# A change to a kernel

A Trainium2 kernel in raw Bass. Each change is traced through the code before it is run; then its result is given, and at the end why.

## The inputs

From the reference program:

~~~python
D_MODEL = 1024
BATCH = 1
SEQ = 1024
DEPTH = 1
PLE_DIM = 256
D_RG = D_MODEL // 2
RG_BLOCKS = 8
RG_BLOCK = D_RG // RG_BLOCKS
CONV_WIDTH = 4
RG_C = 8.0
D_HG = D_MODEL // 2
HG_HEAD_DIM = 128
HG_HEADS = D_HG // HG_HEAD_DIM
HG_CHUNK = 64
D_MIX = D_RG + D_HG
D_IN = 2 * D_RG + 4 * D_HG
EPS = 1e-6
DEPTH_2 = 2
CHUNK = 64
Q_BLOCK = 128
N_A = DEPTH_2 // 2
N_B = DEPTH_2 - N_A
ALPHA = (2.0 * DEPTH_2) ** 0.25
BETA = (8.0 * DEPTH_2) ** -0.25
A_HEAD_DIM = 64
A_HEADS = D_MODEL // A_HEAD_DIM
LORA_W = 64
LORA_A = 64
LORA_G = 128
GN_EPS = 64e-5
B_HEAD_DIM = 64
B_HEADS = D_MODEL // (2 * B_HEAD_DIM)
SUBLN_EPS = 1e-5
REL_BUCKETS = 32
REL_MAX_DIST = 128
D_FF = 4 * D_MODEL
LN_EPS = 1e-5
_drawn_inputs = setup_inputs
def setup_inputs(seed=0):
    out = dict(first_inputs(seed))
    for name, value in second_inputs(seed + 1).items():
        if name != "x":
            out[name + "_2"] = value
    return out
def setup_inputs(seed=0):
    import zlib
    import numpy as np
    out = dict(_drawn_inputs(seed))
    spreads = {}
    factors = {'rg_ba': 8.0,
     'rg_bx': 7.06,
     'hg_lb': 8.0,
     'ple_norm_w': 3.186,
     'b_ple_gate': 3.121,
     'a_w1_2': 8.0,
     'a_w2_2': 8.0,
     'a_a0_2': 7.095,
     'a_k_k_2': 6.255,
     'a_k_a_2': 5.414,
     'a_lnx_g_2': 5.913,
     'a_lnx_b_2': 8.0,
     'b_subln_g_2': 5.21}
    for name, (base, spread) in spreads.items():
        noise = np.random.default_rng([zlib.crc32(name.encode()), seed]).standard_normal(out[name].shape)
        drawn = base * np.exp(spread * noise) if base else spread * noise
        out[name] = __import__('jax').numpy.asarray(drawn.astype(out[name].dtype))
    for name, factor in factors.items():
        out[name] = (out[name] * factor).astype(out[name].dtype)
    return out
~~~

## The kernel

This version passes the check below. Parts that the changes do not touch are left out, as marked.

~~~python
import math
from contextlib import ExitStack
import numpy as np
import concourse.bass as bass
from concourse import mybir
F32, F32R = mybir.dt.float32, mybir.dt.float32r
ALU = mybir.AluOpType
ACT = mybir.ActivationFunctionType
P = 128
T = 1024
D = 1024
KT = D // P
TT = T // P
# ... lines 14 to 17 left out
C = 64
# ... lines 19 to 24 left out
HEAD = 64
HEADS_A = D // HEAD
HEADS_B = D // (2 * HEAD)
# ... lines 28 to 30 left out
LINE = T + P
# ... lines 32 to 43 left out
PAIR = (slice(0, HEAD), slice(HEAD, P))
CONST_AT = {name: sum(n for _, n in CONSTS[:i]) for i, (name, _) in enumerate(CONSTS)}
NCONST = sum(n for _, n in CONSTS)
class Sig:
    def __init__(self, k, name, step=1):
        self.sem, self.step, self.n, self.at = k.ctx.enter_context(k.nc.semaphore(name)), step, 0, {}
        self.k = k
        k.sigs.append(self)
    def mark(self, key):
        self.n += self.step
        assert self.k.counted or key not in self.at, key
        self.at[key] = self.n
        return self.sem, self.step
    def __call__(self, key):
        return self.sem, (self.at[key] if self.k.counted else self.at.get(key, 0))
# ... lines 59 to 61 left out
        self.read = [Sig(k, f"{name}{i}_read") for i in range(len(views))]
# ... lines 63 to 76 left out
    def view(self, key):
        return self.views[self.slot[key]]
    def mark(self, key, i=0):
        return self.read[self.slot[key]].mark((key, i))
    def done(self, key):
        return self.read[self.slot[key]].sem, self.until[key]
# ... lines 83 to 86 left out
        self.do, self.past = do, {}
    def wait_ge(self, sem, value):
        if self.past.get(sem.name, 0) < value:
            self.past[sem.name] = value
            self.do.wait_ge(sem, value)
class Counting:
    def then_inc(self, sem, n):
        return self
    def wait_ge(self, sem, value):
        return self
# ... lines 97 to 100 left out
    def activation(self, *a, **k):
        return self
    def copy(self, *a, **k):
        return self
    def tensor_copy(self, *a, **k):
        return self
    def tensor_tensor(self, *a, **k):
        return self
    def tensor_scalar(self, *a, **k):
        return self
    def scalar_tensor_tensor(self, *a, **k):
        return self
# ... lines 113 to 122 left out
    def dma_start(self, *a, **k):
        return self
# ... lines 125 to 128 left out
def tiles(v, n):
    return v.rearrange("p (k n) -> p k n", n=n)
# ... lines 131 to 144 left out
    done = [0] * len(sides)
    for at in range(1, steps + 1):
# ... lines 147 to 155 left out
    steps = 1
    def tensor(self, pe):
        return iter(())
    def vector(self, ve):
        return iter(())
# ... lines 161 to 169 left out
        self.steps = sum(p.steps for p in phases)
# ... lines 171 to 173 left out
    def vector(self, ve):
        for p in self.phases:
            yield from padded(p.vector(ve), p.steps)
# ... lines 177 to 189 left out
class Core:
    def __init__(self, nc, ctx, a, out_t):
        self.nc, self.ctx, self.out_t, self.a = nc, ctx, out_t, a
        self.sigs, self.slots, self.counted = [], [], False
        def sb(name, words):
            return ctx.enter_context(nc.sbuf_tensor(name, [P, words], F32))
        self.x_t = tiles(sb("x_t", KT * T)[:, :], T)
# ... lines 197 to 205 left out
        self.own = 2 * KT * T
        w_at = 4 * KT * T
        named = {}
        def words_at(word, words, dtype=F32):
            name = f"arena_{dtype.name}_{word}_{words}"
            if name not in named:
                named[name] = nc.alloc_sbuf_tensor_at(name, [P, words], dtype, offset=arena + 4 * word)
            return named[name][:, :]
        self.words_at = words_at
# ... lines 215 to 219 left out
        self.mm = Sig(self, "matmuls")
# ... lines 221 to 225 left out
        self.weights = Weights(self, *[[words_at(w_at + i * WBLK, WBLK, dtype) for i in places]
                                       for places, dtype in ((range(4), F32), (range(4, 8), F32R), (range(4), F32R))])
        self.norm_on_scalar = Sig(self, "norm_on_scalar")
        self.norm_on_vector = Sig(self, "norm_on_vector")
        self.high, self.low_v, self.low_p = Sig(self, "parts_high"), Sig(self, "parts_low_v"), Sig(self, "parts_low_p")
# ... lines 231 to 237 left out
    def area(self, at, n, k=None):
        v = self.words_at(at, n)
        return v if k is None else tiles(v, n // k)
# ... lines 241 to 248 left out
    def dram(self, name, shape):
        return self.nc.dram_tensor(name, shape, F32, kind="Internal").ap()
class Weights:
# ... lines 252 to 254 left out
        self.high, self.low = Sig(k, "weights_high"), Sig(k, "weights_low")
        self.blocks, self.before, self.used_by = [], {}, {}
# ... lines 257 to 259 left out
    def add(self, blocks, before=()):
# ... lines 261 to 275 left out
    def fetch(self, sp, b):
        for i in self.ahead(self.fetched, b, 3):
            if i >= self.n:
                sp.wait_ge(*self.k.mm(self.used_by.get(i - self.n)))
            for over in self.before.get(i, ()):
                sp.wait_ge(*over())
            sp.do.dma_start(self.whole(i), self.blocks[i]).then_inc(*self.block_in[i % self.n].mark(i))
            self.fetched = i + 1
# ... lines 284 to 288 left out
    def lower(self, po, b):
        for i in self.ahead(self.low_up_to, b, 2):
            high, low = self.split(i)
# ... lines 292 to 294 left out
class Product:
    def __init__(self, k, name, blocks, ready, h=None, src=None, kt=KT, ntile=1, before=(), again=None, marks=1):
# ... lines 297 to 303 left out
    def done(self, n):
        return self.k.mm((self.name, self.h, n))
    def over(self):
        return self.done(self.n - 1)
    def view(self, n, h=None):
        unit = self.k.units.view(self.key(n))
        if self.h is not None:
            return unit[:, half(n % 2)]
        return unit if h is None else unit[:, half(h)]
    def mark(self, n, i=0):
        return self.k.units.mark(self.key(n), i if self.h is None else n % 2)
    def read(self, n, i=-1):
        sem, until = self.k.units.done(self.key(n))
        if self.h is None:
            return sem, until if i < 0 else until - self.marks + 1 + i
        return sem, until - (n % 2 == 0 and n < self.n - 1)
    def unit_read(self, n):
        return self.k.units.done(self.key(n))
    def block(self, n):
        return self.first + n // self.ntile
    def tensor(self, pe, n):
# ... lines 325 to 330 left out
        high, low = (tiles(part, self.ntile * P) for part in w.split(b))
# ... lines 332 to 343 left out
class Norm(Phase):
# ... lines 345 to 351 left out
    def parts(self, i):
# ... lines 353 to 402 left out
    steps = 2 + KT
# ... lines 404 to 417 left out
    def vector(self, ve):
        k, name = self.k, self.name
        rstd = k.norm_unit.view((name, "sums"))
        self.inverse(ve, rstd, EPS)
        yield
        yield
        ve.wait_ge(*k.mm((name, "spread")))
        for i in range(KT):
            out = self.x(i) if self.to_x else self.pieces[i % 2]
            if not self.to_x and i >= 2:
                ve.wait_ge(*self.part_ready(i - 2)[0])
            ve.do.scalar_tensor_tensor(out=out, in0=self.x(i), scalar=k.col(self.weight, i), in1=rstd[:, 0:HALF], op0=ALU.mult,
                                       op1=ALU.mult).then_inc(
                *(k.norm_unit.mark((name, "sums")) if i == KT - 1 else k.norm_on_vector.mark((name, "scaled", i))))
            if not self.to_x and i % 2 == 0:
                self.lower(ve, k.low_v, i, out)
            yield
# ... lines 435 to 453 left out
    steps = 1 + KT + 2 + 2 + KT
    def __init__(self, k, name, h, which, acc, work, src, acc_ready, area_free, parts_free=(), split=True):
        super().__init__(k, name, h, acc, work, area_free, parts_free)
        self.which, self.src, self.acc_ready, self.split = which, src, acc_ready, split
# ... lines 458 to 539 left out
        k, x = self.k, tiles(self.k.a["x_t"], T)
# ... lines 541 to 553 left out
    def vector(self, ve):
        ve.wait_ge(*self.k.consts("vec"))
        yield
class Collect(Phase):
    steps = KT
# ... lines 559 to 565 left out
    def vector(self, ve):
        for i in range(KT):
            self.norm.add(ve, i)
            yield
class InProj:
    def __init__(self, k):
# ... lines 572 to 577 left out
        blocks = each(k.a["w_in"])
# ... lines 579 to 587 left out
    steps = KT
    def __init__(self, proj, h):
        self.k, self.proj, self.h, self.product = proj.k, proj, h, proj.by_half[h]
# ... lines 591 to 611 left out
    steps = 4 * JT
    def __init__(self, proj):
        self.k, self.proj, self.product = proj.k, proj, proj.rest
# ... lines 615 to 651 left out
    def vector(self, ve):
        k = self.k
        for j in range(JT):
            yield
        for j in range(JT):
            ve.wait_ge(*self.product.done(JT + j))
            ve.do.tensor_copy(self.proj.f[:, j, :], self.product.view(JT + j)).then_inc(*self.product.mark(JT + j))
            yield
        yield
        for j in range(JT):
            ve.wait_ge(*k.mm(("v_turned", j)))
            ve.do.tensor_copy(self.proj.v_tok[:, :, j * P:(j + 1) * P], tiles(k.units.view(("v_turned", j)), P)).then_inc(
                *k.units.mark(("v_turned", j)))
            yield
# ... lines 666 to 675 left out
        self.on_vector, self.on_scalar = Sig(k, "small_on_vector"), Sig(k, "small_on_scalar")
# ... lines 677 to 704 left out
        ve.do.scalar_tensor_tensor(out=y, in0=poly, scalar=2.0, in1=y, op0=ALU.mult, op1=ALU.add).then_inc(*v.mark("softplus"))
# ... lines 706 to 721 left out
        ac.do.activation(self.z, self.z, ACT.Exp, scale=-1.0).then_inc(*self.on_scalar.mark("z"))
# ... lines 723 to 726 left out
        self.k, self.proj, self.small = k, proj, small
        self.gates = k.tmp.rearrange("p (w j n) -> p w j n", w=2, j=JT)
        self.gate_r, self.gate_i, self.decay, self.mult, self.conv = (k.area(i * T, T) for i in range(8, 13))
        self.on_vector, self.on_scalar = Sig(k, "rg_on_vector"), Sig(k, "rg_on_scalar")
# ... lines 731 to 817 left out
class Hgrn2:
    def __init__(self, k, proj, small):
        self.k, self.proj, self.small = k, proj, small
# ... lines 821 to 823 left out
        self.on_vector, self.on_scalar = Sig(k, "hg_on_vector"), Sig(k, "hg_on_scalar")
# ... lines 825 to 828 left out
    def tensor(self, pe):
        k, v, a = self.k, self.on_vector, self.on_scalar
        pair = lambda x, t: x[:, t * P:(t + 1) * P]
# ... lines 832 to 985 left out
        self.proj = proj
# ... lines 987 to 998 left out
    def vector(self, ve):
        ve.wait_ge(*self.proj.rest.over())
        ve.wait_ge(*self.k.reset_in("reset"))
        self.small.vector(ve)
        by_turns(self.hg.vector(ve), self.rg.vector(ve))
        yield
# ... lines 1005 to 1009 left out
class Out:
    def __init__(self, k, proj, branches):
        self.k, self.branches = k, branches
        at = k.own + KT * T
# ... lines 1014 to 1040 left out
        k, x = self.k, tiles(self.k.a["x_t"], T)
# ... lines 1042 to 1048 left out
    steps = KT
# ... lines 1050 to 1063 left out
    def vector(self, ve):
        for i in range(KT):
            if i % 3 != 2:
                self.lower(ve, self.k.low_v, i)
            yield
# ... lines 1069 to 1074 left out
    steps = KT
    def __init__(self, out, h):
        self.k, self.out, self.h, self.product, self.norm = out.k, out, h, out.out[h], out.norm[h]
# ... lines 1078 to 1085 left out
    def vector(self, ve):
        k = self.k
        for n in range(KT):
            x = self.norm.x(n)
            ve.wait_ge(*self.product.done(n))
            ve.wait_ge(*k.tile_in[self.h][n]("again"))
            ve.do.tensor_tensor(x, self.product.view(n), x, ALU.add).then_inc(*self.product.mark(n))
            if n:
                self.norm.add(ve, n - 1)
            if n == KT - 1:
                self.norm.add(ve, n)
            yield
# ... lines 1098 to 1108 left out
    steps = 2
# ... lines 1110 to 1123 left out
    def vector(self, ve):
        k, out = self.k, self.out
        for i in range(2):
            ve.wait_ge(*k.high(("p", i)))
            ve.do.tensor_tensor(out.p_parts[1][:, i, :], tiles(out.p_raw, T)[:, i, :], out.p_parts[0][:, i, :],
                                ALU.subtract).then_inc(*k.low_v.mark(("p", i)))
            yield
class Ple(Phase):
    steps = KT
    def __init__(self, out):
        self.k, self.out, self.product = out.k, out, out.ple_product
# ... lines 1135 to 1153 left out
    steps = KT
    def __init__(self, out, h):
        self.k, self.out, self.h, self.product, self.norm = out.k, out, h, out.gate_product[h], out.final[h]
# ... lines 1157 to 1183 left out
    def vector(self, ve):
        k, h = self.k, self.h
        for n in range(KT):
            ve.wait_ge(*self.product.read(n))
            ve.wait_ge(*self.out.ple_product.read(n))
            ve.do.tensor_tensor(self.piece(n), self.piece(n), self.out.ple[:, n, half(h)], ALU.mult).then_inc(
                *self.out.gated.mark((h, n)))
            ve.wait_ge(*self.out.gated((h, n)))
            ve.do.tensor_tensor(self.norm.x(n), self.norm.x(n), self.piece(n), ALU.add).then_inc(*self.out.added.mark((h, n)))
            if n:
                self.norm.add(ve, n - 1)
            if n == KT - 1:
                self.norm.add(ve, n)
            yield
# ... lines 1198 to 1201 left out
class MixProj:
    NAMES = ("r", "k", "a", "w", "v", "g")
    MIX = {"r": 0, "w": 1, "k": 2, "v": 3, "a": 4, "g": 5}
    def __init__(self, k, out):
        self.k, self.out = k, out
        a, own = k.a, k.own
# ... lines 1208 to 1218 left out
        self.on_scalar, self.on_vector = Sig(k, "mix_on_scalar"), Sig(k, "mix_on_vector")
# ... lines 1220 to 1223 left out
        self.place = {key: i for i, key in enumerate(self.order)}
        self.parts, self.products = {}, {}
        before = [out.gate_product[h].over for h in range(2)]
        for m in ("r", "k", "v", "g"):
            for h in range(2):
                parts = self.parts[m, h] = MixParts(self, m, h, before[h])
# ... lines 1230 to 1280 left out
        ve.do.scalar_tensor_tensor(out=dst[:, first:], in0=k.x_t[:, j, h * HALF + first - 1:last - 1],
                                   scalar=k.col("a_mu_2", self.MIX[m] * KT + j), in1=dst[:, first:], op0=ALU.mult,
                                   op1=ALU.add).then_inc(*self.on_vector.mark(("mixed", m, h, j)))
# ... lines 1284 to 1286 left out
    def vector(self, ve):
        mix = self.mix
        ve.do.tensor_scalar(mix.rest, mix.k.cols("a_mu_2", 6 * KT), -1.0, 1.0, ALU.mult, ALU.add).then_inc(
            *mix.on_vector.mark("rest"))
        yield
# ... lines 1292 to 1294 left out
        for dst, src in ((mix.lora_in, "lora_in"), (mix.lora_out, "lora_out")):
# ... lines 1296 to 1306 left out
    steps = KT + 1
# ... lines 1308 to 1336 left out
    def vector(self, ve):
        for j in range(KT + 1):
            if j < KT:
                self.mix.shifted_part(ve, self.m, self.h, j, self.piece(j))
            if j and (j - 1) % 3 != 2:
                self.lower(ve, j - 1)
            yield
# ... lines 1344 to 1349 left out
    steps = KT
# ... lines 1351 to 1357 left out
    def vector(self, ve):
        for j in range(KT):
            self.mix.shifted_part(ve, self.m, self.h, j, self.mix.plain[:, j, half(self.h)])
            yield
class MixHalf(Phase):
    steps = KT
    def __init__(self, mix, m, h):
        self.k, self.mix, self.m, self.h, self.product = mix.k, mix, m, h, mix.products[m, h]
# ... lines 1366 to 1388 left out
    def vector(self, ve):
        for n in range(KT):
            if n % 2:
                ve.do.tensor_copy(*self.evacuate(ve, n)).then_inc(*self.product.mark(n))
            yield
# ... lines 1394 to 1398 left out
class LowIn(Phase):
    steps = 2
    def __init__(self, mix, m):
        self.k, self.mix, self.m, self.rows = mix.k, mix, m, LOW_ROWS[m]
# ... lines 1403 to 1406 left out
    def tensor(self, pe):
        k, m, rows, mix = self.k, self.m, self.rows, self.mix
# ... lines 1409 to 1418 left out
    def scalar(self, ac):
        k, m, rows = self.k, self.m, self.rows
# ... lines 1421 to 1427 left out
class LowOut(Phase):
    steps = KT
    def __init__(self, mix, m):
        self.k, self.mix, self.m, self.rows = mix.k, mix, m, LOW_ROWS[m]
    def tensor(self, pe):
        k, m, rows, mix = self.k, self.m, self.rows, self.mix
# ... lines 1434 to 1452 left out
    def vector(self, ve):
        k, mix = self.k, self.mix
        for n in range(KT if self.m == "w" else 0):
            ve.wait_ge(*k.units.done((self.m, n)))
            for h in range(2):
                dst, _ = mix.staged((self.m, h, n))
                ve.do.tensor_scalar(dst, dst, -math.exp(-0.5), None, ALU.mult).then_inc(*mix.on_vector.mark(("w", h, n)))
            yield
# ... lines 1461 to 1467 left out
    steps = 2
# ... lines 1469 to 1488 left out
    def vector(self, ve):
        k, mix = self.k, self.mix
        for h in range(2):
            ve.wait_ge(*k.high(("g_hidden", h)))
            ve.do.tensor_tensor(mix.g_hidden[1][:, 0, half(h)], mix.parts["g", h].piece(0), mix.g_hidden[0][:, 0, half(h)],
                                ALU.subtract).then_inc(*k.low_v.mark(("g_hidden", h)))
            yield
# ... lines 1496 to 1498 left out
class Recurrence(Phase):
    def __init__(self, k, proj):
        self.k, self.proj = k, proj
# ... lines 1502 to 1535 left out
    def block(self, v, j, c):
        return v[:, (j * 2 + c) * P:(j * 2 + c + 1) * P]
# ... lines 1538 to 1541 left out
    def sync(self, sp):
        k, flat = self.k, lambda name, t: self.proj.scratch[name][t].rearrange("p j c -> p (j c)")
# ... lines 1544 to 1618 left out
        ve.do.tensor_tensor(w_, ec_, w_, ALU.subtract).then_inc(*ew.mark(("before", t)))
# ... lines 1620 to 1631 left out
        ve.do.scalar_tensor_tensor(out=t_, in0=a_, scalar=1.0, in1=k_, op0=ALU.subtract, op1=ALU.mult).then_inc(*ew.mark(("k0", t)))
# ... lines 1633 to 1640 left out
        ve.do.scalar_tensor_tensor(out=ar4[:, :, 0, :], in0=chunks(kk_), scalar=-1.0, in1=chunks(w_), op0=ALU.mult,
                                   op1=ALU.mult).then_inc(*ew.mark(("ar_a", t)))
# ... lines 1643 to 1682 left out
        ac.do.activation(self.en_, self.ec_, ACT.Exp, scale=-1.0).then_inc(*ea.mark(("e0", t)))
# ... lines 1684 to 1696 left out
    def scores_pe(self, pe, t):
# ... lines 1698 to 1700 left out
        for c in range(2):
            for h in range(2):
                for s in range(2):
                    bank, rows = main.take(("scores", t, c, h, s)), self.both[s]
# ... lines 1705 to 1858 left out
    def chain_pe(self, pe, t):
        k, ar = self.k, self.ar[t % 2]
        head = lambda v, h: v[:, h * C:(h + 1) * C]
        place = lambda bank, h: bank[self.both[h % 2], h // 2 * C:(h // 2 + 1) * C]
        for c in range(2):
            n, rows = self.chunk(t, c), self.both[c]
# ... lines 1865 to 1906 left out
        for i, rows in enumerate(self.both):
            ac.do.copy(out[:, i], tiles(bank[rows, :], C)).then_inc(*self.chain_s.mark((name, t, c) if i else (name, t, c, 0)))
    def chain_ac(self, ac, t):
        k = self.k
        for c in range(2):
            n, rows = self.chunk(t, c), self.both[c]
# ... lines 1913 to 1993 left out
    def finish_ac(self, ac, t):
# ... lines 1995 to 2005 left out
        for h in range(2):
# ... lines 2007 to 2009 left out
            for i in range(4):
                j = 4 * h + i
                ac.do.activation(self.f2[:, j * P:(j + 1) * P], self.side.view(("y_turned", t, h))[:, i * P:(i + 1) * P], ACT.Identity,
                                 scale=k.col("a_lnx_g_2", j), bias=k.col("a_lnx_b_2", j)).then_inc(
# ... lines 2014 to 2046 left out
    def vector(self, ve):
        ve.wait_ge(*self.proj.over())
        ve.do.memset(self.state, 0.0).then_inc(*self.chain_v.mark("cleared"))
        self.run(ve, self.elementwise_ve, self.scores_ve, self.inverse_ve, self.chain_ve, self.finish_ve)
        yield
# ... lines 2052 to 2069 left out
        self.on_vector = Sig(k, f"{name}_on_vector")
        self.parts = [BranchParts(self, h) for h in range(2)]
        self.product = [Product(k, name, each(w), self.parts[h].ready, h, before=() if h else over) for h in range(2)]
# ... lines 2073 to 2091 left out
    steps = KT
# ... lines 2093 to 2111 left out
    def vector(self, ve):
        for i in range(KT):
            if i % 3 != 2:
                self.lower(ve, self.k.low_v, i)
            yield
# ... lines 2117 to 2122 left out
    steps = KT
    def __init__(self, add, h):
        self.k, self.add, self.h, self.product = add.k, add, h, add.product[h]
# ... lines 2126 to 2133 left out
    def vector(self, ve):
        k, add, h, acc = self.k, self.add, self.h, self.add.acc[:, half(self.h)]
        for n in range(KT):
            res = add.res[:, n, half(h)]
            ve.wait_ge(*self.product.done(n))
            ve.wait_ge(*k.tile_in[h][n](add.name))
            ve.do.scalar_tensor_tensor(out=res, in0=res, scalar=ALPHA, in1=self.product.view(n), op0=ALU.mult,
                                       op1=ALU.add).then_inc(*self.product.mark(n))
            ve.wait_ge(*self.product.read(n))
            if n:
                ve.wait_ge(*add.on_vector(("sum", h, n - 1)))
                ve.do.tensor_tensor(acc, acc, res, ALU.add).then_inc(*add.on_vector.mark(("sum", h, n)))
            else:
                ve.do.tensor_copy(acc, res).then_inc(*add.on_vector.mark(("sum", h, n)))
            yield
# ... lines 2149 to 2156 left out
class Mlp:
    def __init__(self, k, layer, earlier, split):
# ... lines 2159 to 2163 left out
        self.on_vector = Sig(k, f"{self.name}_on_vector")
        self.up, self.down = {}, {}
        for g in range(groups):
            for h in range(2) if g == 0 else [None]:
                self.up[g, h] = Product(k, (self.name, "up", g), each(a["w_up"][layer, g]), earlier[h or 0].part_ready, h, marks=2)
            for h in range(2) if g == self.last else [None]:
                self.down[g, h] = Product(k, (self.name, "down", g), each(a["w_down"][layer, g]), self.hidden_ready(g, h), h,
                                          src=self.hidden)
# ... lines 2172 to 2181 left out
class Up(Phase):
    steps = KT
    def __init__(self, mlp, g, h):
        self.k, self.mlp, self.g, self.product = mlp.k, mlp, g, mlp.up[g, h]
# ... lines 2186 to 2212 left out
    def vector(self, ve):
        k, mlp, g = self.k, self.mlp, self.g
        for n in range(KT):
            for i, h in enumerate(self.product.halves):
                ve.wait_ge(*self.product.read(n, i))
                ve.do.tensor_tensor(k.tmp[:, half(h)], k.tmp[:, half(h)], k.tmp[:, half(h)], ALU.mult).then_inc(
                    *mlp.on_vector.mark(("square", g, n, h)))
            for h in self.product.halves:
                ve.wait_ge(*k.high((mlp.name, g, n, h)))
                ve.do.tensor_tensor(mlp.hidden[1][:, n, half(h)], k.tmp[:, half(h)], mlp.hidden[0][:, n, half(h)],
                                    ALU.subtract).then_inc(*k.low_v.mark((mlp.name, g, n, h)))
            yield
# ... lines 2225 to 2228 left out
class Down(Phase):
    steps = KT
    def __init__(self, mlp, g, h):
        self.k, self.mlp, self.g, self.h, self.product = mlp.k, mlp, g, h, mlp.down[g, h]
# ... lines 2233 to 2244 left out
    def vector(self, ve):
        k, mlp, h = self.k, self.mlp, self.h
        cols = slice(0, T) if h is None else half(h)
        for n in range(KT):
# ... lines 2249 to 2257 left out
            if h is not None:
                ve.wait_ge(*self.product.read(n))
# ... lines 2260 to 2270 left out
class AttnProj:
    def __init__(self, k, earlier):
# ... lines 2273 to 2277 left out
        self.v = Product(k, ("v", "attn"), w_kv[KT:], both_ready)
        self.q = Product(k, ("q", "attn"), each(a["w_q"]), both_ready)
        self.residual = k.dram("residual_attn", [P, KT * T])
        self.q_t = k.x_t
        self.k_parts = tiles(k.words_at(k.own, HEADS_A * T, F32R), T)
# ... lines 2283 to 2288 stand in the diff
                       (Values(self), []), (Queries(self), [])]
    def key_parts(self, n, s, h):
        keys = self.k_parts[:, 2 * n + s, half(h)]
        return keys[PAIR[s]], keys[PAIR[1 - s]]
class SpillResidual(Phase):
    def __init__(self, proj, h):
        self.proj, self.h = proj, h
    def sync(self, sp):
        proj, hs = self.proj, half(self.h)
        sp.wait_ge(*proj.earlier[self.h].x_ready(KT - 1))
        sp.do.dma_start(tiles(proj.residual, T)[:, :, hs], proj.k.x_t[:, :, hs]).then_inc(*proj.spilled[self.h].mark("x"))
        yield
class Keys(Phase):
    steps = KT
    def __init__(self, proj, h):
        self.k, self.proj, self.h, self.product = proj.k, proj, h, proj.keys[h]
    def sync(self, sp):
        for n in range(KT):
            self.k.weights.fetch(sp, self.product.block(n))
# ... lines 2308 to 2312 left out
    def scalar(self, ac):
        proj, h = self.proj, self.h
        for n in range(KT):
            self.k.weights.cast(ac, self.product.block(n))
            ac.wait_ge(*self.product.done(n))
            for s in range(2):
                ac.do.copy(proj.key_parts(n, s, h)[0], self.product.view(n)[PAIR[s]]).then_inc(*proj.key_high.mark((h, n, s)))
            yield
    def vector(self, ve):
        proj, h = self.proj, self.h
        for n in range(KT):
            for s in range(2):
                high, low = proj.key_parts(n, s, h)
                ve.wait_ge(*proj.key_high((h, n, s)))
                ve.do.tensor_tensor(low, self.product.view(n)[PAIR[s]], high, ALU.subtract).then_inc(
                    *(self.product.mark(n) if s else proj.key_low.mark((h, n))))
            yield
# ... lines 2330 to 2333 left out
class Values(Phase):
# ... lines 2335 to 2337 left out
    def sync(self, sp):
        k, proj = self.k, self.proj
        for n in range(KT + 1):
            if n < KT:
                k.weights.fetch(sp, self.product.block(n))
            if n:
                sp.wait_ge(*k.units.done(("v_turned", "attn", n - 1)))
                sp.do.dma_start(proj.v_store[n - 1], k.x_t[:, n - 1, :]).then_inc(*proj.v_stored[(n - 1) % 2].mark(n - 1))
            yield
    def turn(self, pe, j):
        k, key = self.k, ("v_turned", "attn", j)
        out = k.units.take(key)
        pe.wait_ge(*self.product.read(j))
# ... lines 2351 to 2361 left out
    def scalar(self, ac):
        k = self.k
        for n in range(KT):
# ... lines 2365 to 2368 left out
            ac.do.copy(self.proj.buffers[n % 2], self.product.view(n)).then_inc(*self.product.mark(n))
            yield
    def vector(self, ve):
        k = self.k
        yield
        for j in range(KT):
            key = ("v_turned", "attn", j)
            ve.wait_ge(*k.mm(key))
            for spilled in self.proj.spilled:
                ve.wait_ge(*spilled("x"))
            ve.do.tensor_copy(tiles(k.x_t[:, j, :], P), tiles(k.units.view(key), P)).then_inc(*k.units.mark(key))
            yield
    def gpsimd(self, po):
        for n in range(KT):
# ... lines 2383 to 2406 stand in the diff
            self.k.weights.lower(po, self.product.block(n))
            yield
class Heads(Phase):
    def __init__(self, k, proj):
        self.k, self.proj, self.q_t = k, proj, proj.q_t
        work = [k.area(i * T, T) for i in range(14)]
        q_words = k.words_at(14 * T, 2 * T, F32R)
        self.one_hot = k.area(0, LINE)[0:BUCKETS, :]
        self.lines_sb = [k.area((2 + 2 * i) * T, LINE) for i in range(2)]
        self.rel, self.lam = k.area(6 * T, HEADS_B)[0:BUCKETS, :], k.area(7 * T, 4 * HEAD)
        self.lines = k.dram("bias_lines", [HEADS_B, P, LINE])
# ... lines 2418 to 2423 stand in the diff
        self.score = Slots(k, "score", [k.bank(0, 2), k.bank(2, 2)])
# ... lines 2425 to 2431 stand in the diff
        return (b + 1) * P
    def at(self, h, b):
        return h * TT + b
    def before(self, h, b, by):
        i = self.at(h, b) - by
        return self.blocks[i] if i >= 0 else None
    def run(self, *stages):
        for i in range(len(self.blocks) + len(stages) - 1):
            for late, stage in enumerate(stages):
                if 0 <= i - late < len(self.blocks):
                    stage(*self.blocks[i - late])
    def sync(self, sp):
        k = self.k
        sp.wait_ge(*self.proj.q.over())
        for dst, src in ((self.one_hot, k.a["one_hot"]), (self.rel, k.a["rel_bias"]),
                         (self.lam, k.a["lam"].broadcast_to([P, 4 * HEAD]))):
            sp.do.dma_start(dst, src).then_inc(*self.bias_in.mark(src.tensor.name))
# ... lines 2449 to 2469 stand in the diff
        for h in range(HEADS_B):
            for i in range(3):
                unit = k.units.take(("line", h, i))
                pe.wait_ge(*k.units.free(("line", h, i)))
                pe.do.matmul(unit[:, 0:third], self.rel[:, h:h + 1].broadcast_to([BUCKETS, P]),
# ... lines 2475 to 2480 left out
                 lambda h, b: self.weigh_pe(pe, h, b), lambda h, b: self.give_back_pe(pe, h, b))
        yield
    def scores_pe(self, pe, h, b):
        k, n, q = self.k, self.n(b), self.q[(self.at(h, b) // 2) % 2]
# ... lines 2485 to 2493 stand in the diff
                    done = pe.do.matmul(unit[:, c0:min(c0 + HALF, n)], q[:, s, w, at],
                                        self.proj.k_parts[:, 2 * h + s, c0:min(c0 + HALF, n)], start=w == 1, stop=w == 0,
                                        skip_group_check=True)
            done.then_inc(*k.mm.mark(("scored", h, b, s)))
    def turn_pe(self, pe, h, b):
        k, row = self.k, self.rows[self.at(h, b) % 3][0]
# ... lines 2500 to 2505 left out
    def weigh_pe(self, pe, h, b):
        k, attn = self.k, self.turned[self.at(h, b) % 2]
        bank = self.out.take((h, b))
        pe.wait_ge(*self.turn_unit.done((h, b)))
        pe.wait_ge(*self.v_in[h % 2](h))
# ... lines 2511 to 2514 left out
        done.then_inc(*k.mm.mark(("weighed", h, b)))
# ... lines 2516 to 2525 left out
    def scalar(self, ac):
        k, third = self.k, LINE // 3
        for h in range(HEADS_B):
            for i in range(3):
                ac.wait_ge(*k.mm(("line", h, i)))
                if h >= 2:
                    ac.wait_ge(*self.line_stored[h % 2](h - 2))
                ac.do.copy(self.lines_sb[h % 2][:, i * third:(i + 1) * third], k.units.view(("line", h, i))[:, 0:third]).then_inc(
                    *k.units.mark(("line", h, i)))
        ac.wait_ge(*self.on_vector("dots"))
        ac.do.activation(self.dots, self.dots, ACT.Exp).then_inc(*self.on_scalar.mark("dots"))
# ... lines 2537 to 2560 stand in the diff
            row = rows[s][:, 0:self.n(b)]
            ac.do.activation(row, row, ACT.Exp, bias=st[:, 2 + s:3 + s], accum_out=st[:, 4 + s:5 + s]).then_inc(
                *self.on_scalar.mark(("exp", h, b, s)))
    def turn_ac(self, ac, h, b):
        k, i, n = self.k, self.at(h, b), self.n(b)
        ac.wait_ge(*k.mm(("turned", h, b)))
        if i >= 2:
            ac.wait_ge(*k.mm(("weighed", *self.before(h, b, 2))))
        ac.do.copy(self.turned[i % 2][:, 0:n], self.turn_unit.view((h, b))[:, 0:n]).then_inc(*self.turn_unit.mark((h, b)))
    def weigh_ac(self, ac, h, b):
        k, at = self.k, slice(b * P, (b + 1) * P)
# ... lines 2572 to 2574 left out
        ac.do.activation(k.tmp[:, at], self.o[h % 2][:, at], ACT.Square, accum_out=self.sums[:, b:b + 1]).then_inc(
            *self.on_scalar.mark(("square", h, b)))
        if b == TT - 1:
            ac.wait_ge(*self.on_vector(("inverse", h)))
            ac.do.activation(self.rstd, self.rstd, ACT.Sqrt).then_inc(*self.on_scalar.mark(("root", h)))
    def vector(self, ve):
        k, lam, v = self.k, self.lam, self.on_vector
        ve.wait_ge(*self.bias_in(k.a["lam"].tensor.name))
        for i in range(2):
            ve.do.tensor_tensor(lam[:, i * HEAD:(i + 1) * HEAD], lam[:, 2 * i * HEAD:(2 * i + 1) * HEAD],
                                lam[:, (2 * i + 1) * HEAD:(2 * i + 2) * HEAD], ALU.mult).then_inc(*v.mark(("lam", i)))
            ve.wait_ge(*v(("lam", i)))
        ve.do.reduce_sum(self.dots, tiles(lam[:, 0:2 * HEAD], HEAD), mybir.AxisListType.X).then_inc(*v.mark("dots"))
        ve.wait_ge(*self.on_scalar("dots"))
        ve.do.tensor_tensor(self.nlam, self.dots[:, 1:2], self.dots[:, 0:1], ALU.subtract).then_inc(*v.mark("nlam0"))
        ve.wait_ge(*v("nlam0"))
        ve.do.tensor_scalar(self.nlam, self.nlam, -LAMBDA_INIT, None, ALU.add).then_inc(*v.mark("nlam"))
        ve.wait_ge(*self.line_stored[0](HEADS_B - 2))
        ve.wait_ge(*self.line_stored[1](HEADS_B - 1))
# ... lines 2594 to 2596 left out
    def scores_ve(self, ve, h, b):
        k, v, i, n = self.k, self.on_vector, self.at(h, b), self.n(b)
        st, rows, bias = self.stat[i % 4], self.rows[i % 3], self.bias[h % 2]
        ve.wait_ge(*self.window_in[h % 2](h))
        ve.wait_ge(*self.on_pool(("bias", h)))
# ... lines 2602 to 2605 left out
        for s in range(2):
            ve.wait_ge(*k.mm(("scored", h, b, s)))
# ... lines 2608 to 2610 left out
        for s in range(2):
            ve.wait_ge(*self.score.done((h, b, s)))
        ve.do.tensor_scalar(st[:, 2:4], st[:, 0:2], -1.0, None, ALU.mult).then_inc(*v.mark(("ntop", h, b)))
    def combine_ve(self, ve, h, b):
        v, i, n = self.on_vector, self.at(h, b), self.n(b)
        st, rows = self.stat[i % 4], self.rows[i % 3]
        inv, ratio, total = st[:, 0:2], st[:, 6:7], st[:, 4:6]
        ve.wait_ge(*self.on_scalar(("exp", h, b, 1)))
        ve.do.reciprocal(inv, total).then_inc(*v.mark(("inv", h, b)))
        ve.wait_ge(*v(("inv", h, b)))
        ve.do.scalar_tensor_tensor(out=ratio, in0=inv[:, 1:2], scalar=self.nlam, in1=total[:, 0:1], op0=ALU.mult,
                                   op1=ALU.mult).then_inc(*v.mark(("ratio", h, b)))
        ve.wait_ge(*v(("ratio", h, b)))
        ve.do.scalar_tensor_tensor(out=rows[0][:, 0:n], in0=rows[1][:, 0:n], scalar=ratio, in1=rows[0][:, 0:n], op0=ALU.mult,
                                   op1=ALU.add).then_inc(*v.mark(("combined", h, b)))
    def weigh_ve(self, ve, h, b):
        k, v, st = self.k, self.on_vector, self.stat[self.at(h, b) % 4]
        ve.wait_ge(*k.mm(("weighed", h, b)))
# ... lines 2629 to 2632 left out
        if b == TT - 1:
            ve.wait_ge(*self.on_scalar(("square", h, b)))
            if h:
                ve.wait_ge(*v(("normed", h - 1)))
            ve.do.tensor_scalar(self.rstd, self.sums, 1.0 / (2 * HEAD), SUBLN_EPS, ALU.mult, ALU.add).then_inc(
                *v.mark(("variance", h)))
            ve.wait_ge(*v(("variance", h)))
            ve.do.reciprocal(self.rstd, self.rstd).then_inc(*v.mark(("inverse", h)))
    def give_back_ve(self, ve, h, b):
        if b < TT - 1:
            return
        k, v, o = self.k, self.on_vector, self.o[h % 2]
# ... lines 2645 to 2673 stand in the diff
    steps = LayerNorm.steps
    def __init__(self, k, norm, h):
        self.k, self.norm, self.h = k, norm, h
    def sync(self, sp):
        k, hs = self.k, half(self.h)
        for i in range(KT):
            sp.wait_ge(*self.norm.x_ready(i))
            sp.do.dma_start(k.out_t[:, i, hs], k.x_t[:, i, hs]).then_inc(*k.tile_in[self.h][i].mark("out"))
# ... lines 2682 to 2690 left out
def phases_of(k):
# ... lines 2692 to 2698 left out
    mix_out = AddBranch(k, "mix_out", 0, a["w_o"], k.x_t, lambda i: wkv.y_ready(TT - 1), mix.residual, mix.spilled, wkv_over)
# ... lines 2700 to 2702 left out
    heads_over = [lambda: heads.o_ready(HEADS_B - 1)]
    attn_out = AddBranch(k, "attn_out", 2, a["w_bo"], attn.q_t, heads.o_ready, attn.residual, attn.spilled, heads_over)
# ... lines 2705 to 2715 left out
        def vector(ve):
            for phase, beside in phases:
                weave(phase.vector(ve), phase.steps, [(p.vector(ve), p.steps) for p in beside])
# ... lines 2719 to 2736 left out
def shape_constants():
    i, j = np.arange(P)[:, None], np.arange(P)[None, :]
    strict, upto = (i % C) < (j % C), (i % C) <= (j % C)
    parts = {
# ... lines 2741 to 2806 left out
~~~

## The check

Each version is built for the chip and then run in the instruction-level simulator with its race detector on. The run must end, and the outputs must be finite and agree with the reference within bounds. A version can fail by a data race, a semaphore race, a deadlock, NaN or inf, wrong values, a read of memory that it has not written, or a refusal by the build. The simulator fills memory that was never written with NaN and refuses most reads of bytes that still belong to an earlier tile. The race detector takes semaphore waits and drains, with what follows from them, as order. Queue order serves between TensorE's matmuls and transposes, except in the row-tile case below; on another engine it does not order a compute instruction's write after an earlier compute instruction's read, whatever the distance. It also counts as data races, when nothing orders them, two engines on one PSUM bank and 32-partition quadrant, reads included; two matmuls from different row tiles of one tiling mode into one bank and quadrant; and two Pool instructions in which different Q7 cores both read or both write the same 16 partitions, the cores being counted from each operand's start partition. A wait on an engine's compute instruction covers its earlier compute instructions. Most reads of SBUF or PSUM bytes last written under another tensor's name are refused, padding included.

## Change 1, to the kernel above

~~~diff
--- before.py
+++ after.py
@@ -2283,6 +2283,9 @@
         self.v_store = k.dram("v", [HEADS_B, P, T])
         self.buffers = [k.tmp, k.reset]
         self.spilled = [Sig(k, f"spilled_attn_{h}", 16) for h in ("a", "b")]
+        self.q_store = k.dram("queries", [HEADS_B, P, 4 * T])
+        self.q_stored = [Sig(k, f"q{i}_stored", 16) for i in range(2)]
+        self.query_high, self.query_low = Sig(k, "query_high"), Sig(k, "query_low")
         self.v_stored = [Sig(k, f"v{i}_stored", 16) for i in range(2)]
         self.key_high, self.key_low = Sig(k, "key_high"), Sig(k, "key_low")
         self.phases = [(Keys(self, 0), [Chain(earlier[1], SpillResidual(self, 1)), SpillResidual(self, 0)]), (Keys(self, 1), []),
@@ -2383,24 +2386,53 @@
             self.k.weights.lower(po, self.product.block(n))
             yield
 class Queries(Phase):
-    steps = KT
+    steps = KT + 1
     def __init__(self, proj):
         self.k, self.proj, self.product = proj.k, proj, proj.q
+        flat = proj.k.x_t.rearrange("p j n -> p (j n)").bitcast(F32R)
+        self.parts = [flat[:, i * 4 * T:(i + 1) * 4 * T].rearrange("p (b s w n) -> p b s w n", s=2, w=2, n=2 * P) for i in range(2)]
+    def place(self, n, s, w, rows):
+        return self.parts[n % 2][rows, :, s, w, :]
+    def drawn(self, n, s):
+        return tiles(self.product.view(n)[PAIR[s]], 2 * P)
     def sync(self, sp):
-        for n in range(KT):
-            self.k.weights.fetch(sp, self.product.block(n))
+        k, proj = self.k, self.proj
+        for n in range(KT + 1):
+            if n < KT:
+                k.weights.fetch(sp, self.product.block(n))
+            if n:
+                sp.wait_ge(*self.product.read(n - 1))
+                sp.do.dma_start(tiles(proj.q_store[n - 1], T), k.x_t[:, (n - 1) % 2 * 4:(n - 1) % 2 * 4 + 4, :]).then_inc(
+                    *proj.q_stored[(n - 1) % 2].mark(n - 1))
             yield
     def tensor(self, pe):
         for n in range(KT):
             self.product.tensor(pe, n)
             yield
     def scalar(self, ac):
+        proj = self.proj
         for n in range(KT):
             self.k.weights.cast(ac, self.product.block(n))
             ac.wait_ge(*self.product.done(n))
-            ac.wait_ge(*self.proj.v_stored[n % 2](n))
-            ac.do.activation(self.proj.q_t[:, n, :], self.product.view(n), ACT.Copy, scale=HEAD ** -0.5).then_inc(
-                *self.product.mark(n))
+            for j in range(4 * n, 4 * n + 4) if n < 2 else ():
+                ac.wait_ge(*proj.v_stored[j % 2](j))
+            if n >= 2:
+                ac.wait_ge(*proj.q_stored[n % 2](n - 2))
+            for s in range(2):
+                for w in range(2):
+                    ac.do.activation(self.place(n, s, w, PAIR[s if w == 0 else 1 - s]), self.drawn(n, s), ACT.Copy,
+                                     scale=HEAD ** -0.5).then_inc(*proj.query_high.mark((n, s, w)))
+            yield
+    def vector(self, ve):
+        proj = self.proj
+        for n in range(KT):
+            for s in range(2):
+                high = self.place(n, s, 0, PAIR[s])
+                ve.wait_ge(*proj.query_high((n, s, 1)))
+                for w in range(2):
+                    ve.do.scalar_tensor_tensor(out=self.place(n, s, w, PAIR[1 - s if w == 0 else s]), in0=self.drawn(n, s),
+                                               scalar=HEAD ** -0.5, in1=high, op0=ALU.mult, op1=ALU.subtract).then_inc(
+                        *(self.product.mark(n) if s and w else proj.query_low.mark((n, s, w))))
             yield
     def gpsimd(self, po):
         for n in range(KT):
@@ -2418,6 +2450,7 @@
         self.dots, self.nlam = k.small[:, 0:2], k.small[:, 2:3]
         self.bias, self.rows = work[0:2], [work[i:i + 2] for i in (2, 4, 6)]
         self.turned, self.o, self.v = work[8:10], work[10:12], work[12:14]
+        self.q_at = [k.area((14 + i) * T, T) for i in range(2)]
         self.q = [q_words[:, i * T:(i + 1) * T].rearrange("p (s w n) -> p s w n", s=2, w=2) for i in range(2)]
         self.stat = [k.small[:, 8 + 8 * i:16 + 8 * i] for i in range(4)]
         self.sums, self.rstd = k.small[:, 40:48], k.small[:, 48:56]
@@ -2425,7 +2458,8 @@
         self.turn_unit = Slots(k, "turned", [k.bank(4, 2)])
         self.out = Slots(k, "weighed", [k.bank(6), k.bank(7)])
         self.bias_in, self.line_stored = Sig(k, "bias_in", 16), [Sig(k, f"line{i}_stored", 16) for i in range(2)]
-        self.window_in, self.v_in = ([Sig(k, f"{n}{i}_in", 16) for i in range(2)] for n in ("bias_window", "head_v"))
+        self.window_in, self.v_in, self.q_in = ([Sig(k, f"{n}{i}_in", 16) for i in range(2)]
+                                                for n in ("bias_window", "head_v", "head_q"))
         self.on_scalar, self.on_vector, self.on_pool = (Sig(k, f"heads_on_{e}") for e in ("scalar", "vector", "pool"))
         self.blocks = [(h, b) for h in range(HEADS_B) for b in range(TT)]
     def n(self, b):
@@ -2449,21 +2483,37 @@
         for h in range(HEADS_B):
             sp.wait_ge(*k.units.done(("line", h, 2)))
             sp.do.dma_start(self.lines[h], self.lines_sb[h % 2]).then_inc(*self.line_stored[h % 2].mark(h))
-        for h in range(HEADS_B):
-            i = h % 2
-            window = bass.AP(tensor=self.lines.tensor, offset=self.lines[h].offset + P - 1, ap=[[LINE - 1, P], [1, T]])
-            sp.wait_ge(*self.line_stored[0](HEADS_B - 2))
-            sp.wait_ge(*self.line_stored[1](HEADS_B - 1))
-            sp.wait_ge(*self.on_vector("nlam"))
-            if h >= 2:
-                sp.wait_ge(*self.score.done((h - 2, TT - 1, 1)))
-            sp.do.dma_start(self.bias[i], window).then_inc(*self.window_in[i].mark(h))
-            for j in range(2):
-                sp.wait_ge(*self.proj.v_stored[j](KT - 2 + j))
-            if h >= 2:
-                sp.wait_ge(*k.mm(("weighed", h - 2, TT - 1)))
-            sp.do.dma_start(self.v[i], self.proj.v_store[h]).then_inc(*self.v_in[i].mark(h))
-        yield
+        sp.wait_ge(*self.line_stored[0](HEADS_B - 2))
+        sp.wait_ge(*self.line_stored[1](HEADS_B - 1))
+        sp.wait_ge(*self.on_vector("nlam"))
+        self.fetch_head(sp, 0)
+        self.fetch_queries(sp, 0)
+        self.fetch_queries(sp, 1)
+        self.fetch_head(sp, 1)
+        for i in range(2, len(self.blocks) // 2):
+            self.fetch_queries(sp, i)
+            h, pair = divmod(i, TT // 2)
+            if pair == 2 and 1 <= h < HEADS_B - 1:
+                self.fetch_head(sp, h + 1)
+        yield
+    def fetch_head(self, sp, h):
+        k, i = self.k, h % 2
+        window = bass.AP(tensor=self.lines.tensor, offset=self.lines[h].offset + P - 1, ap=[[LINE - 1, P], [1, T]])
+        if h >= 2:
+            sp.wait_ge(*self.score.done((h - 2, TT - 1, 1)))
+        sp.do.dma_start(self.bias[i], window).then_inc(*self.window_in[i].mark(h))
+        for j in range(2):
+            sp.wait_ge(*self.proj.v_stored[j](KT - 2 + j))
+        if h >= 2:
+            sp.wait_ge(*k.mm(("weighed", h - 2, TT - 1)))
+        sp.do.dma_start(self.v[i], self.proj.v_store[h]).then_inc(*self.v_in[i].mark(h))
+    def fetch_queries(self, sp, i):
+        h, pair = divmod(i, TT // 2)
+        sp.wait_ge(*self.proj.q_stored[h % 2](h))
+        if i >= 2:
+            h2, p2 = divmod(i - 2, TT // 2)
+            sp.wait_ge(*self.k.mm(("scored", h2, 2 * p2 + 1, 1)))
+        sp.do.dma_start(self.q_at[i % 2], self.proj.q_store[h][:, pair * T:(pair + 1) * T]).then_inc(*self.q_in[i % 2].mark(i))
     def tensor(self, pe):
         k, third = self.k, LINE // 3
         pe.wait_ge(*self.bias_in(self.k.a["lam"].tensor.name))
@@ -2485,9 +2535,7 @@
         at = slice((b % 2) * P, (b % 2 + 1) * P)
         for s in range(2):
             unit = self.score.take((h, b, s))
-            for half_q in range(2):
-                pe.wait_ge(*self.on_scalar(("q_copied", h, b // 2, half_q)))
-                pe.wait_ge(*self.on_pool(("q_low", h, b // 2, half_q)))
+            pe.wait_ge(*self.q_in[(self.at(h, b) // 2) % 2](self.at(h, b) // 2))
             pe.wait_ge(*self.score.free((h, b, s)))
             for w in (1, 0):
                 for c0 in range(0, n, HALF):
@@ -2537,24 +2585,8 @@
         self.run(lambda h, b: self.scores_ac(ac, h, b), lambda h, b: None, lambda h, b: self.turn_ac(ac, h, b),
                  lambda h, b: self.weigh_ac(ac, h, b))
         yield
-    def queries_ac(self, ac, h, pair):
-        k, i = self.k, h * TT // 2 + pair
-        q, src = self.q[i % 2], self.q_t[:, h, pair * 2 * P:(pair + 1) * 2 * P]
-        ac.wait_ge(*self.proj.q.read(h))
-        if i >= 2:
-            h2, p2 = divmod(i - 2, TT // 2)
-            ac.wait_ge(*k.mm(("scored", h2, 2 * p2 + 1, 1)))
-        for s in range(2):
-            own, other = PAIR[s], PAIR[1 - s]
-            ac.do.copy(q[:, s, 0, :][own], src[own]).then_inc(*self.on_scalar.mark(("q_high", h, pair, s)))
-            ac.do.copy(q[:, s, 1, :][other], src[own]).then_inc(*self.on_scalar.mark(("q_copied", h, pair, s)))
     def scores_ac(self, ac, h, b):
-        k, i = self.k, self.at(h, b)
-        if i == 0:
-            self.queries_ac(ac, 0, 0)
-        if b % 2 == 0 and i + 2 < len(self.blocks):
-            h2, b2 = self.blocks[i + 2]
-            self.queries_ac(ac, h2, b2 // 2)
+        i = self.at(h, b)
         st, rows = self.stat[i % 4], self.rows[i % 3]
         ac.wait_ge(*self.on_vector(("ntop", h, b)))
         for s in range(2):
@@ -2645,29 +2677,17 @@
         ve.wait_ge(*self.on_scalar(("root", h)))
         ve.do.tensor_tensor(tiles(o, P), tiles(o, P), spread(self.rstd, P), ALU.mult).then_inc(*v.mark(("normed", h)))
         ve.wait_ge(*k.mm(("o_turned", h)))
+        for i in range(2):
+            ve.wait_ge(*self.proj.q_stored[i](KT - 2 + i))
         ve.do.tensor_scalar(self.q_t[:, h, :], self.turn_unit.view(("o", h)), k.col("b_subln_g_2"), 1.0 - LAMBDA_INIT, ALU.mult,
                             ALU.mult).then_inc(*self.turn_unit.mark(("o", h)))
     def gpsimd(self, po):
         self.run(lambda h, b: self.scores_po(po, h, b))
         yield
     def scores_po(self, po, h, b):
-        i = self.at(h, b)
         if b == 0:
             po.wait_ge(*self.window_in[h % 2](h))
             po.do.memset(self.bias[h % 2][0:C, T - C:T], NEG).then_inc(*self.on_pool.mark(("bias", h)))
-        if i == 0:
-            self.queries_po(po, 0, 0)
-        if b % 2 == 0 and i + 2 < len(self.blocks):
-            h2, b2 = self.blocks[i + 2]
-            self.queries_po(po, h2, b2 // 2)
-    def queries_po(self, po, h, pair):
-        q, src = self.q[(h * TT // 2 + pair) % 2], self.q_t[:, h, pair * 2 * P:(pair + 1) * 2 * P]
-        for s in range(2):
-            own, other = PAIR[s], PAIR[1 - s]
-            po.wait_ge(*self.on_scalar(("q_copied", h, pair, s)))
-            high = q[:, s, 0, :][own]
-            po.do.tensor_tensor(q[:, s, 1, :][own], src[own], high, ALU.subtract).then_inc(*self.on_pool.mark(("q_low1", h, pair, s)))
-            po.do.tensor_tensor(q[:, s, 0, :][other], src[own], high, ALU.subtract).then_inc(*self.on_pool.mark(("q_low", h, pair, s)))
     def o_ready(self, i):
         return self.turn_unit.done(("o", i))
 class Store(Phase):
~~~

### Trace

1. Hunks in order.
   - AttnProj gains the DRAM store `q_store` [8, 128, 4096], the signals `q_stored` (two, step 16), `query_high` and `query_low`.
   - `Queries` goes to `KT + 1` steps. It splits each query tile into high and low parts in `x_t`, viewed as F32R, and stores them to DRAM.
   - `Heads.__init__` adds `q_at` over arena words 14T to 16T, and adds `q_in`.
   - `Heads.sync` is reordered into `fetch_head` and `fetch_queries`.
   - `scores_pe` waits on `q_in`. `queries_ac` and `queries_po` go.
   - `give_back_ve` gains two `q_stored` waits.

2. Shapes in `Queries`. `flat[:, i * 4 * T:(i + 1) * 4 * T]` is 4096 words, and (b s w n) with s = w = 2 and n = 256 gives b = 4. `place` is [64, 4, 256], and `drawn` cuts 1024 columns into [64, 4, 256]. Even n uses `x_t` rows 0 to 3 and odd n rows 4 to 7. The store takes `(n - 1) % 2 * 4` onward, which is the same rows. They agree.

3. Are the four parts put where the matmul expects them? The removed code had high at (s, 0, own), its copy at (s, 1, other), low at (s, 1, own) and (s, 0, other). The new scalar rows are `PAIR[s if w == 0 else 1 - s]`, and the vector rows are `PAIR[1 - s if w == 0 else s]`. For s = 1: scalar w=0 on 64-127 and w=1 on 0-63; vector w=0 on 0-63 and w=1 on 64-127. This is the old layout.

4. Can ScalarE and VectorE meet in a PSUM bank and quadrant? VectorE waits for `query_high((n, s, 1))`, so while it reads `drawn(n, 0)` on partitions 0-63, ScalarE may read only 64-127. The Trainium skill's PSUM page says that different quadrants of one bank may be accessed together. VectorE has one PSUM input (`in0`) and `high` in SBUF, which is legal. The wait on w = 1 also covers the earlier w = 0 write of `high`.

5. Reuse of the `x_t` halves. For n = 0 the scalar waits for v stores 0 to 3, for n = 1 for 4 to 7, so v rows are out before being overwritten. For n = 2 it waits `q_stored[0](0)`, value 16; for n = 7 `q_stored[1](5)`, value 48. The store of n follows `self.product.read(n)`, marked by the last vector instruction of n, and that follows the scalar's wait for store n-2. So two stores never fill one semaphore together. The v-store waits are the same keys as before, in the same order on ScalarE.

6. Could the sync queue block itself? Step n fetches weights, then waits for `read(n - 1)`. ScalarE at n-1 needs store n-3, issued at step n-2. No cycle shows, though the body of `ahead` is left out.

7. `fetch_queries` for 32 pairs. i = 0 and 1 wait for `q_stored[0](0)`. i = 2 waits for `("scored", 0, 1, 1)`. i = 18 is h = 4, pair 2, and waits for `("scored", 4, 1, 1)`. i = 31 is h = 7, pair 3, and waits for block (7, 3). The source columns `pair * T` hold exactly one b group of 1024 words, in (s w n) order. `q_in[i % 2].mark(i)` is issued after PE consumed i-2, so its count is unambiguous.

8. Does `fetch_head(h + 1)` hold back queries that PE needs first? At i = 4h + 2 it waits for `weighed` of (h-1, 7). PE reaches that a few blocks behind the scores; blocks up to (h, 5) have their pairs issued by then, through i = 4h + 2. The stage list is partly left out, but there is slack for a lag of several blocks. Heads 0 and 1 come first, and h = 1 to 6 bring 2 to 7. All eight are fetched once.

9. Is `q_t` overwritten while a store still reads it? `give_back_ve` waits for stores 6 and 7, the last of each parity. That closes it. The removed pool waits leave the bias `memset` with its own `window_in` wait, and `on_pool(("bias", h))` remains.

10. Who writes the bytes that PE now reads, and under which name? PE reads `q = self.q[(self.at(h, b) // 2) % 2]`. That is a slice of `q_words = k.words_at(14 * T, 2 * T, F32R)`, allocated by `words_at` as an arena tensor whose name is formed from the F32R dtype, 14336 and 2048.

11. The only writer left is `sp.do.dma_start(self.q_at[i % 2], ...)`. `self.q_at = [k.area((14 + i) * T, T) ...]` calls `self.words_at(at, n)` with the default F32. The names are formed from the F32 dtype, 14336 and 1024, then 15360 and 1024. `named` holds one allocation per name, so these are separate tensors placed over the same bytes by `alloc_sbuf_tensor_at`.

12. Could a write under the F32R name come in between? The removed `queries_ac` and `queries_po` were the writers through `self.q`, and no printed line writes through it any more. By contrast the `x_t` side uses `.bitcast(F32R)` on the one tensor, and the weights keep an F32R view of places 0 to 3 beside the F32 one. In `Heads` the write and the read are under different names, with no such bridge.

13. Consequence for the first trip: `q_in[0](0)` reaches 16, PE goes on, and the first score matmul of block (0, 0) reads `q[:, s, w, at]` under the F32R name. The bytes were last written under the F32 name. The check refuses most reads of bytes last written under another tensor's name. The semaphore orders the accesses, so this is no race, and the values would be right bit for bit.

14. Weighing. Layout, slot reuse, PSUM quadrants and the fetch order hold. The name mismatch is met by every schedule at the first score matmul. What remains uncertain is whether the build objects earlier to an F32R matmul operand filled by a DMA, on which the Trainium skill does not say. The forecast is a refused read of another tensor's bytes.

Verdict before the run: it reads memory that it has not written, or goes out of bounds (chance of passing: 14 in 100).

### Result

The version read memory that it had not written, or went out of bounds.

~~~text
RuntimeError: Attempt to read data for sbuf tensor arena_float32r_14336_2048_120 (id: 85) accessed memory that's potentially conflicting with
  - arena_float32_14336_1024_126 (line 212, 
~~~

## Trying a fix

Steps 10 to 13 found this fault: the message's read of `arena_float32r_14336_2048` is `q_words`, and `arena_float32_14336_1024` is `q_at[0]`. The rest is cut. `q_at[1]`, at 15360, has the same slip. The DMA needs an F32 view of `q_words` itself, dtypes matching `q_store`.

~~~diff
--- before.py
+++ after.py
@@ -2451,5 +2451,5 @@
         self.bias, self.rows = work[0:2], [work[i:i + 2] for i in (2, 4, 6)]
         self.turned, self.o, self.v = work[8:10], work[10:12], work[12:14]
-        self.q_at = [k.area((14 + i) * T, T) for i in range(2)]
+        self.q_at = [q_words.bitcast(F32)[:, i * T:(i + 1) * T] for i in range(2)]
         self.q = [q_words[:, i * T:(i + 1) * T].rearrange("p (s w n) -> p s w n", s=2, w=2) for i in range(2)]
         self.stat = [k.small[:, 8 + 8 * i:16 + 8 * i] for i in range(4)]
~~~

Both loads now write the tensor that the matmuls read, at the same words, so the read finds its own bytes. The destination stays F32 like `q_store`, so the sync queue is asked for no cast. The `x_t` view already uses `bitcast` the other way. No space or count changes. What remains is a build objection to an F32R operand filled by an F32 load, now that both carry one name, or a later fault in `Heads` that the first hid; a pass is likelier. Chance of passing: 76 in 100.

The patched version passed the check.

The run confirms the shared name and that the build accepts these loads for F32R matmuls. The patch only quiets the check: addresses, data and waits stay as they were, and it gives up no part of the change; no further place shows the slip. "The DMA needs an F32 view" overstates: matmuls that read an F32R view of `q_at` would also share one tensor with the loads. The patched version was not run on a chip.

## Why change 1 failed

The rule is the check's own: most reads of bytes last written under another tensor's name are refused, these score matmuls' among them, whatever semaphores order the accesses. Before the change, `queries_ac` and `queries_po` wrote through `self.q`, the same views that the matmuls read, so writer and reader had one name. As far as the code shows, only the checker objects: `q_in` orders each load before its matmuls. The failing version was not run on a chip.

The trace in hindsight. The forecast was right. Steps 10 to 13 decided it: the reader's name, the writer's name, no writer left through `self.q`, and the first matmul that meets the pair.

One contrast in step 12 is false: the weights' F32R places 0 to 3 also come from `words_at` with F32R, so they are separately named tensors over the same bytes and no bridge. The `bitcast` of `x_t` is one. The step's conclusion about `Heads` does not depend on the weights.

Step 8 rested on the partly omitted stage list and step 6 on the omitted body of `ahead`. The patched version keeps that fetch order and those waits, so its pass settles both doubts for the simulator. It also settles the doubt in step 14 for this operand: the build accepts the F32R matmul operand here, whose bytes a DMA brings in from the Internal DRAM tensor `q_store` through an F32 `bitcast` of the same tensor. The run showed no second fault behind the first.

To carry over. When a change gives a buffer a new writer or a new reader, a DMA or any other instruction, compare the tensor name under which the bytes were last written with the one under which they are read; two allocations over one address are different tensors to this check, while a bitcast of one is not.
